# A change to a kernel

A Trainium2 kernel in Tile. Each change is traced through the code before it is run; then its result is given, and at the end why.

## The inputs

From the reference program:

~~~python
D_MODEL = 1024
BATCH = 1
SEQ = 2048
DEPTH = 1
CHUNK = 64
GROUP_W = 512
N_GROUPS = 3
D_MIX = N_GROUPS * GROUP_W
H_A = 4
DH_A = GROUP_W // H_A
CONV_K = 4
POOL_WINDOWS = (2, 4, 8, 16)
N_POOL = len(POOL_WINDOWS)
DC_B = GROUP_W // N_POOL
H_C = 4
DH_C = GROUP_W // H_C
N_MEM = 256
EPS = 1e-6
_SIZES = (2 * GROUP_W, GROUP_W, GROUP_W, GROUP_W, 2 * H_A, GROUP_W, GROUP_W, GROUP_W, GROUP_W)
N_IN = sum(_SIZES)
_OFFS = tuple(int(v) for v in np.cumsum(_SIZES)[:-1])
kernel_name = "hybrid_mlstm_pool_memattn_block"
_drawn_inputs = setup_inputs
def setup_inputs(seed: int = 0) -> dict:
    key = jax.random.key(seed)
    ks = jax.random.split(key, 16)
    nrm = jax.random.normal
    f32 = jnp.float32
    x = nrm(ks[0], (BATCH, SEQ, D_MODEL), f32)
    mem = nrm(ks[1], (BATCH, N_MEM, D_MODEL), f32)
    norm_g = 1.0 + 0.1 * nrm(ks[2], (DEPTH, D_MODEL), f32)
    w_in = nrm(ks[3], (DEPTH, D_MODEL, N_IN), f32) * D_MODEL ** -0.5
    b_i = 0.1 * nrm(ks[4], (DEPTH, H_A), f32)
    b_f = jnp.linspace(3.0, 6.0, H_A, dtype=f32)[None, :] + 0.1 * nrm(ks[5], (DEPTH, H_A), f32)
    b_gates = jnp.concatenate([b_i, b_f], axis=-1)
    conv_w = nrm(ks[6], (DEPTH, CONV_K, 2 * GROUP_W), f32) * CONV_K ** -0.5
    conv_b = 0.02 * nrm(ks[7], (DEPTH, 2 * GROUP_W), f32)
    mlstm_norm_g = 1.0 + 0.1 * nrm(ks[8], (DEPTH, GROUP_W), f32)
    pool_w = nrm(ks[9], (DEPTH, N_POOL, DC_B, DC_B), f32) * DC_B ** -0.5
    pool_scale = 1.0 + 0.1 * nrm(ks[10], (DEPTH, GROUP_W), f32)
    mem_norm_g = 1.0 + 0.1 * nrm(ks[11], (DEPTH, D_MODEL), f32)
    w_mem_kv = nrm(ks[12], (DEPTH, D_MODEL, 2 * GROUP_W), f32) * D_MODEL ** -0.5
    w_out = nrm(ks[13], (DEPTH, D_MIX, D_MODEL), f32) * D_MIX ** -0.5
    final_norm_g = 1.0 + 0.1 * nrm(ks[14], (D_MODEL,), f32)
    return {"x": x, "mem": mem, "norm_g": norm_g, "w_in": w_in, "b_gates": b_gates,
            "conv_w": conv_w, "conv_b": conv_b, "mlstm_norm_g": mlstm_norm_g,
            "pool_w": pool_w, "pool_scale": pool_scale, "mem_norm_g": mem_norm_g,
            "w_mem_kv": w_mem_kv, "w_out": w_out, "final_norm_g": final_norm_g}
def setup_inputs(seed=0):
    import zlib
    import numpy as np
    out = dict(_drawn_inputs(seed))
    spreads = {}
    factors = {'conv_b': 24.902, 'mem_norm_g': 8.0, 'mlstm_norm_g': 4.166, 'pool_scale': 4.37}
    for name, (base, spread) in spreads.items():
        noise = np.random.default_rng([zlib.crc32(name.encode()), seed]).standard_normal(out[name].shape)
        drawn = base * np.exp(spread * noise) if base else spread * noise
        out[name] = __import__('jax').numpy.asarray(drawn.astype(out[name].dtype))
    for name, factor in factors.items():
        out[name] = (out[name] * factor).astype(out[name].dtype)
    return out
~~~

## The kernel

This version passes the check below. Parts that the changes do not touch are left out, as marked.

~~~python
import math
from contextlib import ExitStack
import numpy as np
import concourse.bacc as bacc
import concourse.bass as bass
import concourse.tile as tile
from concourse import mybir
from concourse.bass_utils import run_bass_kernel_spmd
from concourse.masks import make_identity
F32 = mybir.dt.float32
F32R = mybir.dt.float32r
AF = mybir.ActivationFunctionType
ALU = mybir.AluOpType
AX = mybir.AxisListType
P = 128
SEQ = 2048
D = 1024
KD = D // P
NB = 4
BW = SEQ // NB
NT = SEQ // P
H = 4
GW = 512
NMEM = 256
MT = NMEM // P
KO = 3 * GW // P
WINS = (2, 4, 8, 16)
EPS = 1e-6
BIG = 1e30
SC = 1.0 / math.sqrt(P)
HL = 15
C_NG, C_MG, C_CW, C_CB, C_OG, C_RAT, NCOL = 0, 8, 16, 48, 56, 64, 128
FORMS = ("A11", "S2", "A12", "S1", "S3", "S4", "A22")
CH_ORDER = (("A11", "B11", "P", True), ("S2", "T2", "U", True), ("A12", "B21", "P", False),
# ... lines 35 to 41 stand in the diff
    dma_out = nc.scalar.dma_start
    NC_ = NT * H
    def r32(t):
        return t.bitcast(F32)
    now = [0]
    due = []
    def later(n, fn):
        due.append((now[0] + n, fn))
# ... lines 50 to 55 left out
    def flush():
        while due:
            tick()
    def pool(name, bufs=1, side="left"):
        cm = tc.tile_pool(name=name, bufs=bufs, side=side, reuse_waits="tile")
# ... lines 61 to 63 left out
    with ExitStack() as outer:
        cp = outer.enter_context(tc.tile_pool(name="cp", bufs=1))
        dp = outer.enter_context(tc.tile_pool(name="dp", bufs=1, space=bass.MemoryType.DRAM))
        ps = outer.enter_context(tc.tile_pool(name="ps", bufs=2, space=bass.MemoryType.PSUM))
        def const(shape, name, dtype=F32):
            return cp.tile(shape, dtype, name=name, tag=name)
        def bank(shape, tag):
            return ps.tile(list(shape), F32, name=tag, tag=tag, bufs={"mm": 4}.get(tag, 2))
        col = const([P, NCOL], "col")
        ident = const([P, P], "ident")
        ones = const([P, P], "ones")
        mask = const([P, P], "mask")
        mhalf = const([P, 16], "mhalf")
        bgb = const([P, 8], "bgb")
# ... lines 78 to 84 stand in the diff
        halo = const([P, 8, 4], "halo")
        uhalo = const([P, 4, 16], "uhalo")
        e16 = const([P, 8], "e16")
        wgp = const([P, KD * 16 + 112], "wgp", F32R)
        wgn = const([P, 4 * 16 + 112], "wgn", F32R)
        d_qk = [dp.tile([P, 4, 8, P], F32, name=f"d_qk{b}", tag=f"d_qk{b}") for b in range(NB)]
        d_y = [dp.tile([P, 4, 8, P], F32, name=f"d_y{b}", tag=f"d_y{b}") for b in range(NB)]
        d_tok = [dp.tile([4, P, 3 * GW], F32, name=f"d_t{b}", tag=f"d_t{b}") for b in range(NB)]
        d_a = dp.tile([NC_, P], F32, name="d_a", tag="d_a")
        d_e = dp.tile([NC_, P], F32, name="d_e", tag="d_e")
        d_km = dp.tile([P, 2, H, NMEM], F32, name="d_km", tag="d_km")
        d_vm = dp.tile([P, 2, MT, GW], F32, name="d_vm", tag="d_vm")
        V.memset(ones, 1.0)
# ... lines 98 to 103 left out
        xcm, xp = pool("xp", side="right")
        wcm, wb = pool("wb")
        ecm, ep = pool("ep")
        pools = {}
        def misc(shape, name, dtype=F32, tag=None, bufs=None):
            return pools["m"].tile(shape, dtype, name=name, tag=tag or name, bufs=bufs)
        def ev(name, dtype=F32, shape=(P, BW), tag=None):
            tag = tag or (name if name in ("s1", "u2") else "e")
            return ep.tile(list(shape), dtype, name=name, tag=tag, bufs=1 if tag == "e" else 2)
        def small(shape, name):
            return pools["m"].tile(shape, F32, name=name, tag="s" + "_".join(map(str, shape)), bufs=4)
        def xslot(i, shape, name, dtype=F32):
            return xp.tile(shape, dtype, name=name, tag=f"x{i}")
        def mm3(po, ah, al, bh, bl, first, last, pin=False):
            ins = T.matmul(po, ah, bh, start=first, stop=False, skip_group_check=True)
            if pin:
                tc.keep_in_program_order(ins)
            T.matmul(po, ah, bl, start=False, stop=False, skip_group_check=True)
            T.matmul(po, al, bh, start=False, stop=last, skip_group_check=True)
        def rsqrt_mean(dst, src, w, n):
            ms = small([P, 16], "ms")
            V.tensor_scalar(ms[:, :w], src, 1.0 / n, EPS, ALU.mult, ALU.add)
            G.tensor_tensor(dst, ms[:, :w], mhalf[:, :w], ALU.pow)
        def bcast(src_cols, w):
            dg = ev("dg", shape=(P, 4, P))
# ... lines 129 to 135 stand in the diff
        def make_y(s):
            return [[[misc([P, BW], f"y{i}{h}{k}") for k in range(4)] for h in range(2)] for i in range(2)]
        def load_y_raw(s, y, i, h):
            b = 2 * s + i
            for k in range(4):
                dma(y[i][h][k], xT[4 * h + k, :, b * BW:(b + 1) * BW])
        def scale_y(s, y, i, halves=(0, 1)):
            b = 2 * s + i
            if 0 in halves:
                rbs[b] = bcast(rt[:, 4 * b:4 * b + 4], 4)
            rb = rbs[b]
            for h in halves:
                for k in range(4):
                    g = col[:, C_NG + 4 * h + k:C_NG + 4 * h + k + 1]
                    V.scalar_tensor_tensor(y[i][h][k], y[i][h][k], g, rb, ALU.mult, ALU.mult)
        def x_split(f, srcs):
            fi = FORMS.index(f)
            xf[f] = []
            for k in range(4):
                t = xp.tile([P, 2, BW], F32R, name=f"x{f}_{k}", tag=f"x{4 * fi + k}")
                A.activation(t[:, 0], srcs[k], AF.Copy)
                V.tensor_tensor(t[:, 1], srcs[k], r32(t[:, 0]), ALU.subtract)
                xf[f].append(t)
        def x_steps(y):
            (a, b_), (c, d) = y
            e = [misc([P, BW], f"ye{k}") for k in range(4)]
# ... lines 162 to 164 left out
            return {
                "A11": lambda: x_split("A11", a),
                "A12": lambda: x_split("A12", b_),
                "pre": lambda: each(G, e, c, d, ALU.add),
                "S2": lambda: (each(V, c, a, c, ALU.subtract), each(V, a, e, a, ALU.subtract), x_split("S2", a)),
                "S1": lambda: x_split("S1", e),
                "S3": lambda: x_split("S3", c),
                "S4": lambda: (each(G, b_, b_, a, ALU.subtract), x_split("S4", b_)),
                "A22": lambda: x_split("A22", d),
            }
        NWF, NWR = 8, 4
        cache = {}
        class Quad:
            def __init__(self, kind, s, i):
                self.kind, self.s, self.i = kind, s, i
                self.tok = kind == "tok"
                self.order = TOK_ORDER if self.tok else CH_ORDER
# ... lines 182 to 195 stand in the diff
                    return
                i = self.i
                js = {"qk": (2 * i, 2 * i + 1), "att": (12 + i, 16 + i), "pool": (None, 8 + i)}[self.kind]
                for j, ch in enumerate(js):
                    if ch is None:
                        u = wb.tile([P, D], F32, name="wr", tag="wr", bufs=4)
                        dma(u, wuT[i])
                        pwr = wb.tile([P, P], F32, name="pwr", tag="pwr")
                        dma(pwr, pw[:, i])
                    t = wb.tile([P, KD, P], F32, name="wr", tag="wr", bufs=4)
                    if ch is None:
                        for half in range(2):
                            pw_ = bank([P, 4, P], "aux")
                            for k in range(4):
                                o = (4 * half + k) * P
                                T.matmul(pw_[:, k], u[:, o:o + P], pwr, start=True, stop=True)
                            A.activation(t[:, 4 * half:4 * half + 4], pw_, AF.Copy)
                    else:
                        dma(t, wch[ch])
                    B[f"B1{j + 1}"], B[f"B2{j + 1}"] = t[:, 0:4], t[:, 4:8]
# ... lines 216 to 220 left out
            def slot(self, f):
                tag = "wf" if room["wf"] else "wr"
                room[tag] -= 1
                self.held.setdefault(f, []).append(tag)
                return wb.tile([P, 2, 2, 256] if self.tok else [P, 2, 4, P], F32R, name="wf", tag=tag, bufs={"wf": NWF, "wr": NWR}[tag])
            def prep(self, f):
# ... lines 227 to 234 left out
                B = self.raw
                if f == "T2":
# ... lines 237 to 240 left out
                    B["T2"] = t2
                if f == "T3":
                    V.tensor_tensor(B["B12"], B["B22"], B["B12"], ALU.subtract)
                    B["T3"] = B["B12"]
                if f == "N4":
                    G.tensor_tensor(B["B21"], B["B21"], B["T2"], ALU.subtract)
                    B["N4"] = B["B21"]
                src = B[f]
                out, kept = [], []
                for kk in range(self.cost):
                    t = self.slot(f)
                    part = src[:, 2 * kk:2 * kk + 2] if self.tok else src
                    A.activation(t[:, 0], part, AF.Copy)
                    V.tensor_tensor(t[:, 1], part, r32(t[:, 0]), ALU.subtract)
                    out.append(t)
                    if self.kept:
                        n = f"d_{self.kind}{self.i}{f}{kk}"
                        d = dp.tile([P, D], F32, name=n, tag=n)
                        dma(d, r32(t).rearrange("p a b c -> p (a b c)"))
                        kept.append(d)
                cache[self.kind, self.i, f] = kept
                self.views(f, out)
        quads = []
        for s in range(2):
            rest = [x for i in range(4) for x in (("qk", i), ("pool", 3 - i))] + [("att", i) for i in range(4)]
            seq = [("tok", 0)] + rest + [("tok", 2), ("tok", 1)] if s == 0 else [("tok", 1), ("tok", 0)] + rest + [("tok", 2)]
            quads += [Quad(n, s, i) for n, i in seq]
        stream = [(q, f[1]) for q in quads for f in q.order]
        state = {"next": 0, "loaded": 0, "spare": False}
        room = {"wf": NWF, "wr": 0}
        last_raw = max(i for i, q in enumerate(quads) if not (q.s and q.kept))
        spare_from = stream[7 * last_raw + 7]
        def load_upto(q):
# ... lines 274 to 288 stand in the diff
                if n < len(quads) and f == ("N4" if q.tok else "T3"):
                    load_upto(quads[n])
        def used(q, f):
            for tag in q.held.pop(f):
                room[tag] += 1
            pump()
        def run_ch(q, d11, d12, d21, d22, done):
            banks = {}
            s1 = u2 = v = None
            for n, (xfm, wfm, acc, opens) in enumerate(q.order):
                if opens:
                    banks[acc] = bank([P, BW], "pt" if q.kind != "att" and acc in "UW" else "mm")
                pp = banks[acc]
                for k in range(4):
                    wh, wl = q.forms[wfm][k]
                    mm3(pp, wh, wl, xf[xfm][k][:, 0], xf[xfm][k][:, 1], opens and k == 0, k == 3, pin=q.kind == "att" and k == 0)
                if n == 0:
                    s1 = ev("s1")
                    A.activation(s1, pp, AF.Copy)
                elif n == 1:
                    u2 = ev("u2")
                    V.tensor_tensor(u2, pp, s1, ALU.add)
                elif n == 2:
                    if d11 is not None:
                        A.activation(d11, pp, AF.Copy)
                    done(0, pp)
                elif n == 3:
                    v = s1
                    V.tensor_tensor(v, pp, u2, ALU.add)
                elif n == 4:
                    V.tensor_tensor(d22, pp, v, ALU.add)
                    done(3, pp)
                elif n == 5:
# ... lines 322 to 328 left out
        def run_tok(q, step=None, pinned=False):
# ... lines 330 to 336 left out
            for n, (xfm, wfm, acc, opens) in enumerate(q.order):
# ... lines 338 to 342 left out
                for bk in range(2):
                    pp = banks[acc][bk]
                    for r in range(2):
                        sl = slice((2 * bk + r) * P, (2 * bk + r + 1) * P)
                        for k in range(4):
                            wh, wl = q.forms[wfm][k]
                            xt = xf[xfm][k]
                            mm3(pp[:, r], xt[:, 0, sl], xt[:, 1, sl], wh, wl, opens and k == 0 and r == 0, k == 3,
                                pin=k == 0 and (opens and r == 1 or pinned and r == 0))
# ... lines 352 to 385 left out
        def gates(s):
            g1, g2 = bank([P, BW], "aux"), bank([P, BW], "aux")
            gs = [ev(f"gs{i}", tag="u2") for i in range(2)]
            def prod(pp, f, wt, k0, first, last):
                for k in range(4):
                    w = wt[:, (k0 + k) * 16:(k0 + k) * 16 + P]
                    T.matmul(pp, w, xf[f][k][:, 0], start=first and k == 0, stop=False, skip_group_check=True)
                    T.matmul(pp, w, xf[f][k][:, 1], start=False, stop=last and k == 3, skip_group_check=True)
# ... lines 394 to 396 left out
            prod(g2, "S3", wgn, 0, True, False)
            prod(g1, "A12", wgp, 4, False, True)
            V.tensor_copy(gs[0][0:16], g1[0:16])
            prod(g2, "A22", wgp, 4, False, True)
            V.tensor_tensor(gs[1][0:16], g2[0:16], ga[0:16], ALU.add)
            def finish_gates():
                for i in range(2):
                    b = 2 * s + i
                    pg = bank([P, 4, 8], "aux")
                    for t in range(4):
                        T.matmul(pg[:, t], gs[i][0:16, t * P:(t + 1) * P], e16[0:16], start=True, stop=True)
                    V.tensor_tensor(gat[:, 4 * b:4 * b + 4], pg, bgb.unsqueeze(1).to_broadcast([P, 4, 8]), ALU.add)
# ... lines 409 to 414 stand in the diff
                t = xslot(24 + i, [P, 2, 2, NMEM], f"mhl{i}", F32R)
                mhl.append(t)
                for q in range(2):
                    k = 2 * i + q
# ... lines 419 to 424 stand in the diff
            A.activation(xr, xr, AF.Square, accum_out=dst)
        def block_rows(b):
            for t in range(4 * b, 4 * b + 4):
                square_rows(xn[t * P:(t + 1) * P], ssq[:, t:t + 1], (4, 5, 16, 17)[t % 4])
        nmw = [0]
        def mem_w(src, shape):
            n = nmw[0] % 2
            nmw[0] += 1
            raw = xslot(18 + n, shape, "mwraw")
            dma(raw, src)
            hi = xslot(20 + 2 * n, shape, "mwh", F32R)
            lo = xslot(21 + 2 * n, shape, "mwl", F32R)
            A.activation(hi, raw, AF.Copy)
            V.tensor_tensor(lo, raw, r32(hi), ALU.subtract)
            return hi, lo
        pkm = []
        def mem_k(h, W):
# ... lines 442 to 448 stand in the diff
            raw = xslot(12 + h % 2, [P, NMEM], "kmt")
            V.tensor_tensor(raw, pp, rmb, ALU.mult)
            hl = xslot(14 + h % 2, [P, 2, NMEM], "kmhl", F32R)
            A.activation(hl[:, 0], raw, AF.Copy)
            V.tensor_tensor(hl[:, 1], raw, r32(hl[:, 0]), ALU.subtract)
            dma_out(d_km[:, :, h], r32(hl))
# ... lines 455 to 466 stand in the diff
                    V.tensor_scalar(raw, pvm[i], rm[:, i:i + 1], None, ALU.mult)
                    hl = xslot(24 + i, [P, 2, GW], "vmhl", F32R)
                    A.activation(hl[:, 0], raw, AF.Copy)
                    V.tensor_tensor(hl[:, 1], raw, r32(hl[:, 0]), ALU.subtract)
                    dma_out(d_vm[:, :, i], r32(hl))
        mcm, pools["m"] = pool("m0")
# ... lines 473 to 514 stand in the diff
        dma(bgb, bg.partition_broadcast(P))
        wgr = misc([P, KD, 8], "wgr")
        dma(wgr, wgt)
        wv = wgp[:, 0:KD * 16].rearrange("p (k c) -> p k c", k=KD)
# ... lines 519 to 541 stand in the diff
                t, jj = ts[j], 2 * q.i + j
# ... lines 543 to 549 stand in the diff
                def end():
                    A.activation(c, c, AF.Silu)
                    for i in range(2):
                        dma_out(d_qk[2 * s + i][:, :, jj, :], c[:, i * BW:(i + 1) * BW].rearrange("p (a b) -> p a b", a=4))
                for i in range(3):
                    later(i + 1, lambda i=i: tap(2 - i))
                later(5, end)
            def done(n, pp):
                if n == 1:
                    later(1, lambda: finish_ch(1))
                if n == 2:
                    later(1, lambda: finish_ch(0))
            run_ch(q, ts[0][:, 3:3 + BW], ts[1][:, 3:3 + BW], ts[0][:, 3 + BW:], ts[1][:, 3 + BW:], done)
        def row_norms(t):
            xr = misc([P, D], "xnr")
            dma(xr, xn[t * P:(t + 1) * P])
            A.activation(xr, xr, AF.Square, accum_out=ssq[:, t:t + 1])
        def gate_stats():
# ... lines 568 to 589 left out
            def s1():
                for dst, t in ((igT, igc), (lfT, lf)):
                    pt = bank([NC_, P], "aux")
# ... lines 593 to 597 left out
            def s2():
                pt = bank([1, 2, NC_], "aux")
                T.matmul(pt[:, 0], bT[:, P - 1:P], ident[:NC_, :NC_], start=True, stop=True)
                T.matmul(pt[:, 1], cm[:, P - 1:P], ident[:NC_, :NC_], start=True, stop=True)
                V.tensor_copy(rows[:, 0:2], pt)
# ... lines 603 to 610 left out
            def s3():
                pt = bank([P, NC_], "aux")
                T.matmul(pt, ones[0:1], dc, start=True, stop=True)
                A.activation(decay, pt, AF.Exp)
                pt = bank([NC_, 1], "aux")
                T.matmul(pt, mp_, ones[0:1, 0:1], start=True, stop=True)
                V.tensor_copy(mpc[:NC_], pt)
# ... lines 618 to 624 left out
                dma(d_a, Am)
                dma(d_e, Em)
            def s4():
                pt = bank([P, 3, NC_], "aux")
                for i, t in enumerate((aT, wT, fl)):
                    T.transpose(pt[:, i], t, ident[:NC_, :NC_])
                V.tensor_copy(tcols, pt)
            for i, f in enumerate((s1, s2, s3, s4)):
                later(3 * i + 3, f)
# ... lines 634 to 640 stand in the diff
            V.tensor_tensor(ql, src, r32(qh), ALU.subtract)
            pes, pts, tt = [], [], []
            def scores(half):
                pS = bank([P, 2, NMEM], "aux")
                for i in range(2):
                    sl = slice((2 * half + i) * P, (2 * half + i + 1) * P)
                    mm3(pS[:, i], qh[:, sl], ql[:, sl], kv["kmh"][:, h], kv["kml"][:, h], True, True)
                nm = small([P, 2], "nmx")
                V.tensor_reduce(nm, pS, AX.X, ALU.max)
                V.tensor_scalar(nm, nm, -SC, None, ALU.mult)
                pe = misc([P, 2, NMEM], "pe", bufs=2)
                sm = small([P, 2], "smx")
                for i in range(2):
                    A.activation(pe[:, i], pS[:, i], AF.Exp, scale=SC, bias=nm[:, i:i + 1], accum_out=sm[:, i:i + 1])
                V.reciprocal(sm, sm)
                for i in range(2):
                    V.tensor_scalar(pe[:, i], pe[:, i], sm[:, i:i + 1], None, ALU.mult)
                pes.append(pe)
            def transposes(half):
                if half == 0:
                    pts.extend(bank([P, BW], "pt") for _ in range(MT))
                for m in range(MT):
                    for i in range(2):
                        o = (2 * half + i) * P
                        T.transpose(pts[m][:, o:o + P], pes[half][:, i, m * P:(m + 1) * P], ident)
                if half == 1:
                    for m in range(MT):
                        th = misc([P, BW], "th", F32R, bufs=2)
                        tl = misc([P, BW], "tl", F32R, bufs=2)
                        A.activation(th, pts[m], AF.Copy)
                        V.tensor_tensor(tl, pts[m], r32(th), ALU.subtract)
                        tt.append((th, tl))
            def pv():
                po = bank([P, BW], "aux")
                sl = slice(h * P, (h + 1) * P)
# ... lines 676 to 686 stand in the diff
            q1 = ev("q1")
            def done(n, pp):
                if n == 0:
                    attend(h, 2 * s, pp, zs[0])
                elif n == 1:
                    A.activation(zs[0], zs[0], AF.Silu)
# ... lines 693 to 699 stand in the diff
            win = WINS[g]
            L = 2 * BW
            u = misc([P, HL + L], "uext")
            z = misc([P, L], "zb")
            if s == 0:
                G.memset(u[:, 0:HL], 0.0)
            else:
                G.tensor_copy(u[:, 0:HL], uhalo[:, g, 0:HL])
            def sums():
# ... lines 709 to 711 left out
                def add(step):
                    src = cur[0]
                    t = misc([P, HL + L], "usum", bufs=2)
                    o = HL - (win - 2 * step)
                    V.tensor_tensor(t[:, o:], src[:, o:], src[:, o - step:HL + L - step], ALU.add)
                    cur[0] = t
                def diff():
                    src = cur[0]
                    if s == 0:
                        V.tensor_tensor(src[:, HL:HL + 16], src[:, HL:HL + 16], col[:, C_RAT + 16 * g:C_RAT + 16 * g + 16], ALU.mult)
                    p = src[:, HL:]
                    V.scalar_tensor_tensor(p, p, 1.0 / win, u[:, HL:], ALU.mult, ALU.subtract)
                def end():
                    V.tensor_tensor(z, cur[0][:, HL:], z, ALU.mult)
                    for i in range(2):
                        dma(d_y[2 * s + i][:, :, g, :], z[:, i * BW:(i + 1) * BW].rearrange("p (a b) -> p a b", a=4))
                n = win.bit_length() - 1
                for i in range(n):
                    (add if i == 0 else lambda st: later(i, lambda: add(st)))(1 << i)
                later(n, diff)
                later(n + 1, end)
            def done(n, pp):
                if n == 1:
                    A.activation(z[:, 0:BW], z[:, 0:BW], AF.Silu)
                elif n == 3:
                    A.activation(z[:, BW:], z[:, BW:], AF.Silu)
                elif n == 2:
                    later(1, sums)
            run_ch(q, u[:, HL:HL + BW], z[:, 0:BW], u[:, HL + BW:], z[:, BW:], done)
        def row_norms(t):
            xr = misc([P, D], "xnr")
            dma(xr, xn[t * P:(t + 1) * P])
# ... lines 744 to 755 stand in the diff
                pooling(next(it))
            if not s:
                rsqrt_mean(rt[:, 8:16], ssq[:, 8:16], 8, D)
            flush()
            close(mcm)
        def attention_stage(s, step=None):
# ... lines 762 to 769 stand in the diff
            run_tok(next(it), step, pinned=True)
            flush()
            close(mcm)
        kv = {}
        mixed_stage(0)
        attention_stage(0)
        mcm, pools["m"] = pool("m4")
        y = make_y(1)
        for i in range(2):
            for h in range(2):
                load_y_raw(1, y, i, h)
        xs = x_steps(y)
        old = dict(xf)
        new = {}
        def turn(n):
            if n == 0:
                scale_y(1, y, 0)
                scale_y(1, y, 1)
                xs["pre"]()
            else:
                f = TOK_ORDER[n - 1][0]
                xf.clear()
                xs[f]()
# ... lines 793 to 795 left out
        run_tok(next(it), turn)
        xs["A22"]()
        new["A22"] = xf["A22"]
        xf.update(new)
        run_tok(next(it))
        run_tok(next(it))
        flush()
        close(mcm)
        korder = [8, 7, 9, 6, 10, 5, 11, 4, 0, 1, 2, 3]
        wslots = [8, 10, 4, 6, 12, 14, 16, 18, 20, 22, 24, 26]
        woh, wol = {}, {}
        def prep_wo(i):
# ... lines 808 to 814 stand in the diff
                A.activation(woh[k], raw, AF.Copy)
                V.tensor_tensor(wl, raw, r32(woh[k]), ALU.subtract)
            else:
                g = col[:, C_OG + k:C_OG + k + 1]
                A.activation(woh[k], raw, AF.Copy, scale=g)
                V.scalar_tensor_tensor(wl, raw, g, r32(woh[k]), ALU.mult, ALU.subtract)
        def load_y(c):
            b, cc = divmod(c, 4)
            yr = xp.tile([P, 8, P], F32, name="yr", tag="x0")
            dma(yr, d_y[b][:, cc])
            yh = xp.tile([P, 8, P], F32R, name="ybh", tag=f"x{1 + c % 2}")
            yl = (fp if c % 2 else xp).tile([P, 8, P], F32R, name="ybl", tag="ybl" if c % 2 else "x3")
            A.activation(yh, yr, AF.Copy)
            G.tensor_tensor(yl, yr, r32(yh), ALU.subtract)
            return yh, yl
        def last_step(n):
            if n == 2:
                ybs[0] = load_y(0)
            elif n > 2:
# ... lines 834 to 844 left out
        def out_k(c, i, ys, cols_=(0, 1)):
# ... lines 846 to 862 left out
        def load_chunk(c, dma=nc.sync.dma_start):
            b, cc = divmod(c, 4)
# ... lines 865 to 872 left out
            if c < NV:
                vts.append(sp.tile([P, H, P + 1], F32, name=f"vt{c}", tag=f"vt{c}", bufs=1))
# ... lines 875 to 880 left out
        def cell(c):
# ... lines 882 to 925 left out
            def s_h():
# ... lines 927 to 935 left out
                sq = st([P, P], "sq")
# ... lines 937 to 964 left out
        def finish(c, xr):
# ... lines 966 to 970 left out
            for n in range(2):
                sl = slice(n * 512, (n + 1) * 512)
# ... lines 973 to 978 left out
            if last:
                for n in range(2):
                    sl = slice(n * 512, (n + 1) * 512)
# ... lines 982 to 1024 left out
def _layout(inp):
    f = lambda n: np.asarray(inp[n])
    x, mem = f("x")[0], f("mem")[0]
    win, wkv, wout = f("w_in")[0], f("w_mem_kv")[0], f("w_out")[0]
    cc = np.ascontiguousarray
    def chtile(w, c0):
        return w[:, c0:c0 + P].reshape(KD, P, P).transpose(1, 0, 2).reshape(P, D)
    chs = [j * P for j in range(8)] + [o + j * P for o in (3080, 3592, 4104) for j in range(4)]
    wch = np.stack([chtile(win, c) for c in chs]).reshape(20, P, KD, P)
    def moving(w, nk):
        kk = w.shape[0] // P // nk
        return w.reshape(kk, nk, P, w.shape[1]).transpose(0, 2, 1, 3).reshape(kk, P, nk * w.shape[1])
    wtok = np.stack([win[:, 1024 + 512 * n:1536 + 512 * n].reshape(2, 4, P, 2, 256).transpose(0, 3, 2, 1, 4).reshape(2, 2, P, 1024) for n in range(3)])
    wgt = win[:, 2560:2568].reshape(KD, P, 8).transpose(1, 0, 2)
    wkm = np.stack([chtile(wkv, h * P) for h in range(H)]).reshape(H, P, KD, P)
    wvm = moving(wkv[:, GW:], 2).reshape(4, P, 2, GW)
    tr = lambda v, n: v.reshape(n, P).T
    ratio = np.array([[w / min(t + 1, w) for t in range(16)] for w in WINS], x.dtype).reshape(1, 64)
    cols = np.concatenate([
        tr(f("norm_g")[0], KD), tr(f("mem_norm_g")[0], KD),
        f("conv_w")[0].reshape(4, 8, P).transpose(2, 1, 0).reshape(P, 32), tr(f("conv_b")[0], 8),
        tr(f("mlstm_norm_g")[0], 4), tr(f("pool_scale")[0], 4), np.broadcast_to(ratio, (P, 64))], axis=1)
# ... lines 1047 to 1053 stand in the diff
    }
def kernel(**inputs):
    arrays = {f"in_{n}_dram": a for n, a in _layout(inputs).items()}
    nc = bacc.Bacc("TRN2", target_bir_lowering=False, num_devices=1, dynamic_dma_scratch_size=1024)
    args = [nc.dram_tensor(n, a.shape, mybir.dt.from_np(a.dtype), kind="ExternalInput").ap() for n, a in arrays.items()]
    out = nc.dram_tensor("out_0_dram", (SEQ, D), F32, kind="ExternalOutput").ap()
    with tile.TileContext(nc, schedule_with_timeline_sim=True) as tc:
        hybrid_block(tc, *args, out)
    r = run_bass_kernel_spmd(nc, [arrays], core_ids=[0])
    return r.results[0]["out_0_dram"].reshape(1, SEQ, D)
~~~

## The check

Each version is built for the chip and then run in the instruction-level simulator with its race detector on. The run must end, and the outputs must be finite and agree with the reference within bounds. A version can fail by a data race, a semaphore race, a deadlock, NaN or inf, wrong values, a read of memory that it has not written, or a refusal by the build. The simulator fills memory that was never written with NaN and refuses most reads of bytes that still belong to an earlier tile. Tile gives a tile its slot at its first write; tiles of one tag take their slots in the order in which the code first writes them, while other ready work may be reordered; a deadlock over slots is found when the kernel is built.

## Change 1, to the kernel above

~~~diff
--- before.py
+++ after.py
@@ -35,7 +35,7 @@
             ("S1", "T1", "V", True), ("S3", "T3", "W", True), ("S4", "B22", "V", False), ("A22", "N4", "W", False))
 TOK_ORDER = (("A11", "B11", "P", True), ("A12", "B21", "P", False), ("S2", "T2", "U", True),
              ("S1", "T1", "V", True), ("S3", "T3", "W", True), ("S4", "B22", "V", False), ("A22", "N4", "W", False))
-def hybrid_block(tc, xT, xn, memn, memT, wch, wuT, wtok, wgt, wkm, wvm, wo, pw, cols, bg, gf, out):
+def hybrid_block(tc, xT, xn, memT, wch, wuT, wtok, wgt, wkm, wvm, wo, pw, cols, bg, gf, out):
     nc = tc.nc
     V, A, G, T = nc.vector, nc.scalar, nc.gpsimd, nc.tensor
     dma = nc.sync.dma_start
@@ -78,7 +78,6 @@
         rt = const([P, NT], "rt")
         ssq = const([P, NT], "ssq")
         rm = const([P, MT], "rm")
-        ssm = const([P, MT], "ssm")
         gat = const([P, NT, 8], "gat")
         tcols = const([P, 3, NC_], "tcols")
         decay = const([P, NC_], "decay")
@@ -129,7 +128,7 @@
             for i in range(w):
                 V.tensor_scalar(dg[:, i], ident, src_cols[:, i:i + 1], None, ALU.mult)
             pb = bank([P, 4, P], "aux")
-            T.matmul(pb[:, :w], ones, dg[:, :w], start=True, stop=True)
+            tc.keep_in_program_order(T.matmul(pb[:, :w], ones, dg[:, :w], start=True, stop=True))
             return pb[:, :w].rearrange("p a b -> p (a b)")
         xf = {}
         rbs = {}
@@ -182,14 +181,17 @@
                 self.cost = 2 if self.tok else 1
                 self.forms = {}
                 self.held = {}
+                self.raw = {}
                 self.kept = not (self.tok and i == 0)
-            def load(self):
+            def load(self, cols_=(0, 1)):
                 if self.s and self.kept:
                     return
-                B = self.raw = {}
+                B = self.raw
                 if self.tok:
-                    for h in range(2):
-                        for j in range(2):
+                    for j in range(2):
+                        for h in range(2):
+                            if f"B{h + 1}{j + 1}" in B or j not in cols_:
+                                continue
                             t = wb.tile([P, 4, 256], F32, name="wr", tag="wr", bufs=4)
                             dma(t.rearrange("p a b -> p (a b)"), wtok[self.i, h, j])
                             B[f"B{h + 1}{j + 1}"] = t
@@ -274,15 +276,16 @@
             while state["loaded"] <= quads.index(q):
                 quads[state["loaded"]].load()
                 state["loaded"] += 1
-        def pump():
-            while state["next"] < len(stream):
+        def pump(only=None):
+            while state["next"] < len(stream) if only is None else state["next"] < only:
                 q, f = stream[state["next"]]
                 if (q, f) == spare_from and not state["spare"]:
                     state["spare"] = True
                     room["wr"] += NWR
                 if room["wf"] + room["wr"] < q.cost:
                     return
-                load_upto(q)
+                if only is None:
+                    load_upto(q)
                 q.prep(f)
                 state["next"] += 1
                 n = quads.index(q) + 1
@@ -409,6 +412,7 @@
             return finish_gates
         mhl = []
         def mem_load():
+            pr = bank([P, MT], "pt")
             for i in range(4):
                 raw = xslot(8 + i, [P, 2, NMEM], "mraw")
                 dma(raw, memT[2 * i:2 * i + 2].rearrange("k p m -> p k m"))
@@ -419,6 +423,13 @@
                     g = col[:, C_MG + k:C_MG + k + 1]
                     A.activation(t[:, 0, q], raw[:, q], AF.Copy, scale=g)
                     V.scalar_tensor_tensor(t[:, 1, q], raw[:, q], g, r32(t[:, 0, q]), ALU.mult, ALU.subtract)
+                    sq = xslot(6 + q, [P, NMEM], "msq")
+                    A.activation(sq, raw[:, q], AF.Square)
+                    for m in range(MT):
+                        ins = T.matmul(pr[:, m:m + 1], sq[:, m * P:(m + 1) * P], ones[:, 0:1],
+                                       start=k == 0 and m == 0, stop=k == KD - 1, skip_group_check=True)
+                        tc.keep_in_program_order(ins)
+            rsqrt_mean(rm, pr, MT, D)
         def square_rows(src, dst, slot):
             xr = xslot(slot, [P, D], "rows")
             dma(xr, src)
@@ -442,7 +453,7 @@
             pp = bank([P, NMEM], "mm")
             for k in range(KD):
                 t = mhl[k // 2]
-                mm3(pp, W[0][:, k], W[1][:, k], t[:, 0, k % 2], t[:, 1, k % 2], k == 0, k == KD - 1)
+                mm3(pp, W[0][:, k], W[1][:, k], t[:, 0, k % 2], t[:, 1, k % 2], k == 0, k == KD - 1, pin=k == 0)
             pkm.append(pp)
         def mem_k_out(h):
             pp = pkm[h]
@@ -455,12 +466,12 @@
         pvm = []
         def mem_v(q, W):
             if q == 0:
-                pvm.extend(bank([P, GW], "pt") for _ in range(MT))
+                pvm.extend(bank([P, GW], "aux") for _ in range(MT))
             for i in range(MT):
                 for kk in range(2):
                     k = 2 * q + kk
                     sl = slice(i * P, (i + 1) * P)
-                    mm3(pvm[i], mhl[q][:, 0, kk, sl], mhl[q][:, 1, kk, sl], W[0][:, kk], W[1][:, kk], k == 0, k == KD - 1)
+                    mm3(pvm[i], mhl[q][:, 0, kk, sl], mhl[q][:, 1, kk, sl], W[0][:, kk], W[1][:, kk], k == 0, k == KD - 1, pin=kk == 0)
             if q == 3:
                 for i in range(MT):
                     raw = xslot(18 + i, [P, GW], "vmt")
@@ -473,42 +484,27 @@
         dma(col, cols)
         y = make_y(0)
         xs = x_steps(y)
-        W = []
         mem_load()
-        W.append(mem_w(wkm[0], [P, KD, P]))
+        W = [mem_w(wkm[0], [P, KD, P])]
         block_rows(0)
         rsqrt_mean(rt[:, 0:4], ssq[:, 0:4], 4, D)
         W.append(mem_w(wkm[1], [P, KD, P]))
         load_y_raw(0, y, 0, 0)
+        quads[0].load((0,))
         mem_k(0, W[0])
         W.append(mem_w(wkm[2], [P, KD, P]))
-        load_upto(quads[0])
-        load_y_raw(0, y, 0, 1)
-        for i in range(MT):
-            square_rows(memn[i * P:(i + 1) * P], ssm[:, i:i + 1], 6 + i)
-        rsqrt_mean(rm, ssm, MT, D)
-        mem_k(1, W[1])
         scale_y(0, y, 0, (0,))
         xs["A11"]()
-        pump()
-        rmb = misc([P, NMEM], "rmb")
-        A.activation(rmb, bcast(rm, MT), AF.Copy)
-        mem_k_out(0)
-        mem_k_out(1)
-        W.append(mem_w(wkm[3], [P, KD, P]))
-        mem_k(2, W[2])
-        mem_k_out(2)
+        pump(2)
+        mem_k(1, W[1])
+        load_y_raw(0, y, 0, 1)
         scale_y(0, y, 0, (1,))
         xs["A12"]()
-        Wv = [mem_w(wvm[0], [P, 2, GW])]
-        mem_k(3, W[3])
-        mem_k_out(3)
-        Wv.append(mem_w(wvm[1], [P, 2, GW]))
         block_rows(1)
         rsqrt_mean(rt[:, 4:8], ssq[:, 4:8], 4, D)
-        for h in range(2):
-            load_y_raw(0, y, 1, h)
-        scale_y(0, y, 1)
+        load_y_raw(0, y, 1, 0)
+        rmb = misc([P, NMEM], "rmb")
+        Wv = []
         V.tensor_tensor(e16[0:16], ident[0:16, 0:8], ident[0:16, 8:16], ALU.add)
         V.memset(r32(wgp[:, KD * 16:]), 0.0)
         V.memset(r32(wgn[:, 4 * 16:]), 0.0)
@@ -519,23 +515,44 @@
         A.activation(wv[:, :, 0:8], wgr, AF.Copy)
         V.tensor_tensor(wv[:, :, 8:16], wgr, r32(wv[:, :, 0:8]), ALU.subtract)
         V.tensor_scalar(wgn[:, 0:64], r32(wgp[:, 0:64]), -1.0, None, ALU.mult)
-        def first_step(n):
-            if n < 2:
-                for i in range(2):
-                    def go(q=2 * n + i):
-                        mem_v(q, Wv[q])
-                        if q < 2:
-                            Wv.append(mem_w(wvm[q + 2], [P, 2, GW]))
-                    later(i + 1, go)
-            for f in (("pre", "S2"), ("S1",), (), ("S3",), ("S4",), ("A22",), ())[n]:
-                xs[f]()
+        def first(n):
+            if n == 1:
+                A.activation(rmb, bcast(rm, MT), AF.Copy)
+                mem_k_out(0)
+                mem_k_out(1)
+                mem_k(2, W[2])
+                mem_k_out(2)
+                W.append(mem_w(wkm[3], [P, KD, P]))
+                load_y_raw(0, y, 1, 1)
+                load_upto(quads[0])
+            elif n == 2:
+                scale_y(0, y, 1)
+                xs["pre"]()
+                Wv.append(mem_w(wvm[0], [P, 2, GW]))
+            elif n == 3:
+                mem_k(3, W[3])
+                mem_k_out(3)
+                Wv.append(mem_w(wvm[1], [P, 2, GW]))
+                xs["S2"]()
+            elif 4 <= n < 8:
+                mem_v(n - 4, Wv[n - 4])
+                if n < 6:
+                    Wv.append(mem_w(wvm[n - 2], [P, 2, GW]))
+            for m, f in ((5, "S1"), (6, "S3"), (8, "S4"), (10, "A22")):
+                if n == m:
+                    xs[f]()
+        for n in range(12):
+            later(n + 1, lambda n=n: first(n))
         it = iter(quads)
-        run_tok(next(it), first_step)
+        run_tok(next(it), pinned=True)
         flush()
         close(mcm)
-        def conv(q):
+        def conv_tiles():
+            return ([misc([P, 3 + 2 * BW], "text", bufs=2) for _ in range(2)],
+                    [misc([P, 2 * BW], "cacc", bufs=2) for _ in range(2)])
+        def conv(q, tiles=None):
             s = q.s
-            ts = [misc([P, 3 + 2 * BW], "text", bufs=2) for _ in range(2)]
+            ts, cs = tiles or conv_tiles()
             for j in range(2):
                 V.tensor_copy(ts[j][:, 0:3], halo[:, 2 * q.i + j, 0:3])
             def finish_ch(j):
@@ -543,7 +560,7 @@
                 if s == 0:
                     V.tensor_copy(halo[:, jj, 0:3], t[:, 2 * BW:2 * BW + 3])
                 w = lambda i: col[:, C_CW + 4 * jj + i:C_CW + 4 * jj + i + 1]
-                c = misc([P, 2 * BW], "cacc", bufs=2)
+                c = cs[j]
                 A.activation(c, t[:, 3:], AF.Identity, scale=w(3), bias=col[:, C_CB + jj:C_CB + jj + 1])
                 def tap(i):
                     V.scalar_tensor_tensor(c, t[:, i:i + 2 * BW], w(i), c, ALU.mult, ALU.add)
@@ -634,7 +651,7 @@
         def emit_y(slot, b, pp, z):
             V.tensor_tensor(z, pp, z, ALU.mult)
             dma(d_y[b][:, :, slot, :], z.rearrange("p (a b) -> p a b", a=4))
-        def attend(h, b, src, z, gap=1):
+        def attend(h, b, src, z):
             qh = misc([P, BW], "qh", F32R, bufs=2)
             ql = misc([P, BW], "ql", F32R, bufs=2)
             A.activation(qh, src, AF.Copy)
@@ -676,11 +693,11 @@
                 for m in range(MT):
                     mm3(po, kv["vmh"][:, m, sl], kv["vml"][:, m, sl], tt[m][0], tt[m][1], m == 0, m == MT - 1)
                 emit_y(4 + h, b, po, z)
-            later(gap, lambda: scores(0))
-            later(2 * gap, lambda: scores(1))
-            later(3 * gap, lambda: transposes(0))
-            later(4 * gap, lambda: transposes(1))
-            later(6 * gap, pv)
+            later(2, lambda: scores(0))
+            later(3, lambda: scores(1))
+            later(5, lambda: transposes(0))
+            later(6, lambda: transposes(1))
+            later(8, pv)
         def attention(q):
             s, h = q.s, q.i
             zs = [misc([P, BW], "z", bufs=3) for _ in range(2)]
@@ -693,7 +710,7 @@
                 elif n == 3:
                     A.activation(zs[1], zs[1], AF.Silu)
                 else:
-                    attend(h, 2 * s + 1, q1, zs[1], 2 if h == 3 else 1)
+                    attend(h, 2 * s + 1, q1, zs[1])
             run_ch(q, None, zs[0], q1, zs[1], done)
         def pooling(q):
             s, g = q.s, q.i
@@ -744,12 +761,13 @@
             A.activation(xr, xr, AF.Square, accum_out=ssq[:, t:t + 1])
         def mixed_stage(s):
             mcm, pools["m"] = pool(f"m1{s}")
+            tiles = conv_tiles()
             later(1, gates(s))
             if s:
                 tick()
                 gate_stats()
             for i in range(4):
-                conv(next(it))
+                conv(next(it), tiles if i == 0 else None)
                 if not s:
                     row_norms(8 + 2 * i)
                     row_norms(9 + 2 * i)
@@ -762,8 +780,8 @@
             mcm, pools["m"] = pool(f"m2{s}")
             kmhl = misc([P, 2, H, NMEM], "kmhl", F32R)
             vmhl = misc([P, 2, MT, GW], "vmhl", F32R)
-            dma(r32(kmhl), d_km)
-            dma(r32(vmhl), d_vm)
+            dma_out(r32(kmhl), d_km)
+            dma_out(r32(vmhl), d_vm)
             kv["kmh"], kv["kml"], kv["vmh"], kv["vml"] = kmhl[:, 0], kmhl[:, 1], vmhl[:, 0], vmhl[:, 1]
             for _ in range(4):
                 attention(next(it))
@@ -808,7 +826,10 @@
             k = korder[i]
             wl = xp.tile([P, D], F32R, name=f"wol{k}", tag=f"x{wslots[i] + 1}")
             woh[k] = xp.tile([P, D], F32R, name=f"woh{k}", tag=f"x{wslots[i]}")
-            raw = xp.tile([P, D], F32, name="woraw", tag=f"x{2 - 2 * (i % 2)}")
+            if i < 8:
+                raw = xp.tile([P, D], F32, name="woraw", tag=f"x{2 - 2 * (i % 2)}")
+            else:
+                raw = wb.tile([P, D], F32, name="woraw", tag="wr", bufs=4)
             wol[k] = wl
             dma(raw, wo[k])
             if k >= 8:
@@ -1047,7 +1068,7 @@
     wuT = win[:, 2568:3080].T.reshape(4, P, D)
     pw = f("pool_w")[0].transpose(1, 0, 2)
     return {
-        "xT": cc(x.T.reshape(KD, P, SEQ)), "xn": cc(x), "memn": cc(mem), "memT": cc(mem.T.reshape(KD, P, NMEM)),
+        "xT": cc(x.T.reshape(KD, P, SEQ)), "xn": cc(x), "memT": cc(mem.T.reshape(KD, P, NMEM)),
         "wch": cc(wch), "wuT": cc(wuT), "wtok": cc(wtok), "wgt": cc(wgt), "wkm": cc(wkm), "wvm": cc(wvm),
         "wo": cc(wout.reshape(KO, P, D)), "pw": cc(pw), "cols": cc(cols),
         "bg": cc(f("b_gates")[0]), "gf": cc(f("final_norm_g")),
~~~

### Trace

1. The diff, in order.
 - `memn` leaves the signature, and `ssm` is dropped.
 - `bcast`: its aux-bank matmul is kept in program order.
 - `Quad.load(cols_)`: can load the tok `wr` tiles in two parts; `raw` moves to the constructor.
 - `pump(only)`: bounded by stream index, with no `load_upto`.
 - `mem_load`: a `pt` bank `pr`, eight `msq` tiles in x6/x7, 16 ones-matmuls, then `rm`.
 - `mem_k`, `mem_v`: pins; `pvm` moves from tag `pt` to `aux`.
 - Prologue: reordered, with memory work moved into `first(n)` on ticks 1 to 12.
 - `conv_tiles`: text and cacc tiles made up front.
 - `attend`: fixed delays 2, 3, 5, 6, 8.
 - `attention_stage`: kv loads go on the scalar queue.
 - `prep_wo`: raw uses `wr` from i=8. `_layout`: `memn` removed.

2. Arguments. `_layout` drops `memn` between `xn` and `memT`, and the signature drops it at the same position. `args` follows dictionary order, so xT, xn, memT, wch line up. The only shown readers of `memn` and `ssm` are in the deleted `square_rows` loop.

3. `mem_load` values. For k=0, m=0 the matmul has start true and clears the bits of the bank in all four quadrants. For k=0, m=1, start is false, column 1's bit is clear, and the product overwrites. For k=1 to 7 both columns add, and k=7 stops. Could m=1 be issued ahead of m=0? `tc.keep_in_program_order(ins)` pins each one. The product is sq[:,128 tokens].T times ones[:,0:1], a [128,1] sum of squares over 128 features; eight of them cover D=1024. `rsqrt_mean(rm, pr, MT, D)` reads PSUM on the Vector engine and passes SBUF `ms` to the Pool engine, which is legal, since the Pool engine touches no PSUM. `ones` is set by `V.memset(ones, 1.0)` earlier. The new path for `rm` is right.

4. Partial raw loading. `quads[0].load((0,))` creates B11 and B21. `pump(2)` preps stream entries 0 and 1, A11/B11 and A12/B21, at cost 2 each: four of eight `wf` slots. Does the later full load repeat them? `if f"B{h + 1}{j + 1}" in B or j not in cols_` skips both, so the later full load adds only B12 and B22. Four `wr` tiles in all; `loaded` stays 0 until then. After prep(1), `f == "N4"` is false, so no early load follows. This closes.

5. The x tags decide the new prologue. `FORMS` is A11, S2, A12, S1, S3, S4, A22, and `x_split` uses `tag=f"x{4 * fi + k}"`. So A11 has x0-3, S2 x4-7, A12 x8-11, S1 x12-15, S3 x16-19, S4 x20-23, A22 x24-27. `xslot` passes no bufs and its siblings share tags; the pool default is `bufs=1`, so each tag has one slot.

6. Early borrowers. msq uses x6/x7, finished before S2. mraw uses x8-11, finished before A12. Rows use x4, x5, x16, x17 through `block_rows(1)`, before S2 and S3. kmt and kmhl use x12-15: `mem_k_out(3)` is at n=3 and S1 at n=5. All of these borrowers precede the form that owns the tag.

7. `first(n)` by hand. `later(n + 1, ...)` puts n=0 on tick 1 and n=11 on tick 12, in order.
 - n=1: rmb, outputs of heads 0 to 2, wkm[3].
 - n=2: scale, `pre`, wvm[0] (raw x18, hi/lo x20/21).
 - n=3: head 3, wvm[1] (x19, x22/23), S2.
 - n=4: `mem_v(0)`, wvm[2] (x18, x20/21).
 - n=5: `mem_v(1)`, wvm[3] (x19, x22/23), then S1.
 - n=6: `mem_v(2)`, then `xs["S3"]()`, which first-writes x16, x17, x18, x19.
 - n=7: `mem_v(3)`, whose q == 3 branch runs `raw = xslot(18 + i, [P, GW], "vmt")` for i=0 and 1, giving x18 and x19.
 - n=8: S4 on x20-23, after the last read of wvm[3]. n=10: A22 on x24-27, after mhl and vmhl.

8. Can vmt take x18 and x19 at n=7? Their holders are then the S3 tiles for k=2 and k=3. A slot returns only when every access of its tile is done. Their readers still to come include run_tok's S3 form, `prod(g2, "S3", wgn, 0, True, False)` in `gates(0)`, and every later quad of s=0. All are coded after vmt's first write. In the old code, `first_step(1)` scheduled mem_v 2 and 3 one and two ticks later and S3 came at step 3; the new list puts S3 before mem_v(3).

9. Might vmt merely be delayed until S3's last reader? `V.tensor_scalar(raw, pvm[i], rm[:, i:i + 1], None, ALU.mult)` is what empties pvm[i]. The change made pvm two banks of `aux`, and `bank` gives `aux` two buffers. So while vmt waits, both aux banks are held. `gates(0)` opens with `g1, g2 = bank([P, BW], "aux"), bank([P, BW], "aux")`, first-written after pvm. Its S3 products write g2 while reading all four S3 tiles, k=3 in x19 included.
 The chain: vmt in x18/x19 waits for release of S3; release waits for gates' S3 matmuls; those need an aux bank; the aux banks wait for pvm's reads; those reads write vmt. It is closed. No reordering avoids it, because first writes of one tag follow code order.

10. A second chain exists without aux: attention's `dma_out(r32(vmhl), d_vm)` needs d_vm, made from vmt, yet the att quads and the last tok quad of s=0 still read `xf["S3"]`. Attention's score work needs aux banks too.

11. Remaining places, briefly. Conv tiles: text and cacc have two buffers and two tiles up front, with text first-written in the order j=0, 1. `attend` delays keep scores, transposes and pv in order; the left-out tick lines do not change the chain above. `dma_out` kv reads follow DRAM tile dependencies. The last four woraw tiles use `wr` slots of [P,1024] float32, the same size as other `wr` tiles.

12. Weighing. The norm path, partial load and argument change hold. The x18/x19 order inversion, closed by the two aux banks, does not depend on timing; it should be met at build time as a slot deadlock, before any value could be wrong.

Verdict before the run: it deadlocks (chance of passing: 4 in 100).

### Result

The version deadlocked.

~~~text
DeadlockException: Deadlock detected!
Tile pwr_1432 (needed by I-1433, InstDMACopy from kernel.py::206) is waiting for a slot of tag 'pwr' (without tag= or offset=, a tile's tag is its name) of pool 'wb' (bufs=1); all of that tag's slots are held by pwr_1042.
Tile vmt_876 (needed by I-877, InstTensorScalarPtr from kernel.py::478) is waiting for a slot of tag 'x18' of pool 'xp' (bufs=1); all of that tag's slots are held by xS3_2_820.
Tile vmt_882 (needed by I-883, InstTensorScalarPtr from kernel.py::478) is waiting for a slot of tag 'x19' of pool 'xp' (bufs=1); all of that tag's slots are held by xS3_3_823.
Tile aux_1045 (needed by I-1046, InstMatmult from kernel.py::213) is waiting for a slot of tag 'aux' (without tag= or offset=, a tile's tag is its name) of pool 'ps' (bufs=2); all of that tag's slots are held by aux_688, aux_689.
Tile pt_1212 (needed by I-1213, InstMatmult from kernel.py::117) is waiting for a slot of tag 'pt' (without tag= or offset=, a tile's tag is its name) of pool 'ps' (bufs=2); all of that tag's slots are held by pt_888, pt_889.
If the tiles on a line above must be live at the same time, raise bufs= for their tag or give some of them another tag.
  line 1081, in kernel: with tile.TileContext(nc, schedule_with_timeline_sim=True) as tc:
~~~

## Trying a fix

Steps 7 to 9 found it: vmt_876 and vmt_882 want x18 and x19, which xS3_2_820 and xS3_3_823 hold. The pvm banks aux_688 and aux_689 stay full behind them and block aux_1045. The pt and pwr lines likely follow. vmt needs slots that no split form has taken: x26 and x27, whose mhl tiles end with mem_v(3).

~~~diff
--- before.py
+++ after.py
@@ -475,5 +475,5 @@
             if q == 3:
                 for i in range(MT):
-                    raw = xslot(18 + i, [P, GW], "vmt")
+                    raw = xslot(26 + i, [P, GW], "vmt")
                     V.tensor_scalar(raw, pvm[i], rm[:, i:i + 1], None, ALU.mult)
                     hl = xslot(24 + i, [P, 2, GW], "vmhl", F32R)
~~~

The last reads of mhl[2] and mhl[3] precede the first writes of vmt, and A22 takes x26 and x27 only at n=10. So pvm drains, the aux banks return, and S3 keeps its place at n=6. The tags already hold 4 KiB tiles per partition, so no space is added. The remaining risk is a second fault hidden so far, such as the order of the pinned matmuls or the woraw tiles in wr, which rests on left-out lines. Chance of passing: 77 in 100.

The patched version passed the check.

The run confirms that `vmt` in x26 and x27 ends the slot circle for the check; it was not run on a chip. The patch cures the fault and leaves S3 at n=6. It adds one order: A22's k=2 and k=3 tiles now also wait for the last read of `vmt`. The cause says "whose mhl tiles end with mem_v(3)"; x26 holds mhl[2], last read by `mem_v(2)`.

## Why change 1 failed

The rule comes from the message: a tile waits while "all of that tag's slots are held", and every x tag has one slot. A borrower whose own write drains the banks that the owner's readers depend on must come before that owner, or use another slot. Moved alone to after the owner's last reader, it would still leave those banks full while the readers wait for them. Before the change, `mem_v` 2 and 3 were scheduled from `first_step(1)` and S3 came at step 3, after them if each step runs at least one tick, which rests on left-out lines; that order protected these slots.

On a chip. The build stops while the instructions are being ordered, so no program exists and nothing reaches a chip.

The trace in hindsight. The verdict was right. Step 8 decided it.

Step 9's cycle through `pvm`, `aux` and S3 holds, but it takes `gates(0)` as the aux waiter. The message's waiter is aux_1045, needed by the pool-weight `T.matmul` in `load`, with pwr_1042 held meanwhile.

Step 2 is wrong about `ssm`: the deleted `square_rows` loop only writes it, and its reader is `rsqrt_mean(rm, ssm, MT, D)` after that loop. The diff deletes that line too, so the step's conclusion stands.

The chain that step 10 calls second starts at the same `vmt` wait, which the patched version has removed.

Step 4's "`loaded` stays 0 until then" and step 11's claim about the tick lines rest on left-out lines. The norm path and the partial load are cleared by the patched version's pass in the simulator.

To carry over. When a change moves steps of a prologue that borrows one-slot tags, list for each tag the first writes in code order and find every borrower that comes after the long-lived owner. Such a borrower waits for the owner's last reader, which is safe only where none of those readers depends on what the borrower does. If the borrower drains PSUM banks, check whether the owner's readers or their weight preparation need banks of that tag.
